# A change to a kernel

A Trainium2 kernel in raw Bass. Each change is traced through the code before it is run; then its result is given, and at the end why.

## The inputs

From the reference program:

~~~python
D_MODEL = 2048
BATCH = 1
SEQ = 256
DEPTH = 2
HEAD_DIM = 128
ROPE_THETA = 10000.0
NORM_EPS = 1e-6
A_HEADS = 8
A_WIDTH = A_HEADS * HEAD_DIM
DIL_CONFIGS = ((128, 1), (512, 4), (2048, 16))
B_HEADS = 4
B_VDIM = 2 * HEAD_DIM
B_WIDTH = B_HEADS * B_VDIM
Q_BLOCK = 128
C_HEADS = D_MODEL // HEAD_DIM
C_WIDTH = C_HEADS * HEAD_DIM
MOBA_BLOCK = 256
MOBA_TOPK = 3
MOBA_Q_CHUNK = 16
AB_IN = 3 * A_WIDTH + 3 * B_WIDTH + (A_WIDTH + B_WIDTH)
C_IN = 4 * C_WIDTH
N_AB = (DEPTH + 1) // 2
N_C = DEPTH // 2
DEPTH_2 = 1
GRID_W = 64
CTX_LEN = 256
EPS = 1e-6
D_SGU = D_MODEL // 4
SGU_HEADS = 4
SGU_HD = D_SGU // SGU_HEADS
SGU_CHUNK = 128
D_MLSTM = D_MODEL // 2
MLSTM_HEADS = 4
MLSTM_HD = D_MLSTM // MLSTM_HEADS
MLSTM_CHUNK = 128
QK_CONV = 3
D_POOL = D_MODEL // 4
POOL_WINDOWS = (2, 4, 8, 16)
POOL_GC = D_POOL // len(POOL_WINDOWS)
N_GATES = 2 * 2 * MLSTM_HEADS
OFF_U = 0
OFF_V = OFF_U + D_SGU
OFF_P = OFF_V + D_SGU
OFF_Q = OFF_P + D_POOL
OFF_O = OFF_Q + D_MLSTM
def setup_inputs(seed=0):
    out = dict(first_inputs(seed))
    for name, value in second_inputs(seed + 1).items():
        if name != "x":
            out[name + "_2"] = value
    return out
def setup_inputs(seed=0):
    import zlib
    import numpy as np
    out = dict(_drawn_inputs(seed))
    spreads = {}
    factors = {'norm_ab': 3.896,
     'subln_ab': 7.206,
     'norm_c': 8.0,
     'final_norm': 2.671,
     'ctx_2': 4.337,
     'c_ctx_2': 4.682,
     'ada_b_2': 2.958,
     'norm_mix_2': 4.111,
     'norm_ffn_2': 19.4,
     'sgu_norm_2': 8.0,
     'sgu_b_2': 4.645,
     'mlstm_norm_2': 41.325,
     'pool_scale_2': 3.379,
     'qk_conv_2': 3.021}
    for name, (base, spread) in spreads.items():
        noise = np.random.default_rng([zlib.crc32(name.encode()), seed]).standard_normal(out[name].shape)
        drawn = base * np.exp(spread * noise) if base else spread * noise
        out[name] = __import__('jax').numpy.asarray(drawn.astype(out[name].dtype))
    for name, factor in factors.items():
        out[name] = (out[name] * factor).astype(out[name].dtype)
    return out
~~~

## The kernel

This version passes the check below. Parts that the changes do not touch are left out, as marked.

~~~python
import math
from contextlib import ExitStack
import numpy as np
import concourse.bass as bass
from concourse import mybir
F32, F32R, BF16 = mybir.dt.float32, mybir.dt.float32r, mybir.dt.bfloat16
I32, U32 = mybir.dt.int32, mybir.dt.uint32
ALU, ACT, AX = mybir.AluOpType, mybir.ActivationFunctionType, mybir.AxisListType
P = 128
S = 256
T = S // P
D = 2048
K = D // P
HD = 128
EPS = 1e-6
NEG = -1e30
N = 512
KC = 2
Q = K // KC
RAW = 4
WS = 4
PRE = 4
GRID_W, WINDOWS = 64, (2, 4, 8, 16)
MH, MD = 4, 256
U_AT, V_AT, PL_AT, Q_AT, O_AT, K_AT, VM_AT, G_AT = 0, 512, 1024, 1536, 2560, 3584, 4608, 5632
PH, PK, NK = 8, 16, 128
DIL = ((128, 1), (512, 4), (2048, 16))
def shape_constants():
# ... lines 29 to 35 left out
    eye = np.eye(P, dtype=np.float32)
# ... lines 37 to 49 left out
def window_tables():
    rows, cols = S // GRID_W, GRID_W
# ... lines 52 to 61 left out
def kernel_body(nc, A, out):
    ctx = ExitStack()
    with ctx:
        BASE = 16512
        H_AT = BASE
        X_AT = H_AT + 65536
        XT_AT = X_AT + 16384
        RAW_AT = XT_AT + 32768
        WS_AT = RAW_AT + 32768
        C_AT = WS_AT + 32768
        cursor = [C_AT]
        def at(name, shape, offset, dt=F32):
            return nc.alloc_sbuf_tensor_at(name, shape, dt, offset=offset)
        def const(name, shape, dt=F32):
# ... lines 76 to 80 left out
        def sem(name):
            return ctx.enter_context(nc.semaphore(name))
        h = at("h", [P, T, 4 * D], H_AT)
        h_r = at("h_r", [P, T, 4 * D], H_AT, F32R)
        x = at("x", [P, T, D], X_AT)
        xt_hi = at("xt_hi", [P, K, S], XT_AT, F32R)
        xt_lo = at("xt_lo", [P, K, S], XT_AT + 16384, F32R)
        raw = at("raw", [P, RAW, KC, N], RAW_AT)
        w_hi = at("w_hi", [P, WS, N], WS_AT, F32R)
# ... lines 90 to 96 stand in the diff
        g_ab = const("g_ab", [P, K])
        g_c = const("g_c", [P, K])
        first_const = cursor[0]
        rope_cos = const("rope_cos_sb", [P, T, HD])
# ... lines 101 to 109 left out
        m_col = const("m_col", [P, 12, K])
# ... lines 111 to 114 left out
        mod = const("mod", [P, 3, K])
# ... lines 116 to 118 left out
        rot_at = cursor[0]
# ... lines 120 to 151 left out
        rows = {n: at(f"row_{n}", [MH, 2, S], XT_AT + 16384 + i * 2048) for i, n in enumerate(("i", "f", "b", "m", "a_true", "nm_true", "wk", "wp"))}
# ... lines 153 to 160 left out
        conv = [at(f"conv{i}", [P, S], WS_AT + 16640 + i * 1024) for i in range(2)]
        mlstm_g = at("mlstm_g", [P, 1024], WS_AT + 18688)
        square = at("square", [P, 1024], WS_AT + 22784)
        def state(d, hh, b):
            o = 5632 + (hh * 2 + b) * (MD + 1)
            return h[:, d, o:o + MD + 1]
        sgu_w = at("sgu_w_sb", [P, 4, P], WS_AT)
        sgu_g = at("sgu_g", [P, 512], WS_AT + 2048)
        pool_w = at("pool_w_sb", [P, 4, P], WS_AT + 4096)
# ... lines 170 to 178 stand in the diff
        pq_t = [at(f"pq_t{i}", [P, T, 4, P], H_AT + 24576 + i * 4096) for i in range(2)]
        less = [at(f"less{t}", [P, 4, NK], o) for t, o in ((0, WS_AT + 16384), (1, XT_AT + 26624))]
        cand = [at(f"cand{t}", [P, PH, 256], o) for t, o in ((0, WS_AT + 18432), (1, XT_AT + 2048))]
        less2 = [at(f"less2{t}", [P, 6, 256], o) for t, o in ((0, WS_AT + 26624), (1, XT_AT + 10240))]
        match = [at(f"match{t}", [P, PH * PK, 16], o) for t, o in ((0, WS_AT), (1, XT_AT + 16384))]
        top_v = at("top_v", [P, T, 16, 16], RAW_AT + 16384)
        top_i = at("top_i", [P, T, 16, 16], RAW_AT + 18432, U32)
        top_f = at("top_f", [P, T, 16, 16], RAW_AT + 20480)
        best_v = at("best_v", [P, T, PH, PK], RAW_AT + 22528)
# ... lines 188 to 194 left out
        count16 = at("count16_sb", [P, 16], RAW_AT + 30848)
        keys = at("keys", [P, 2, NK], RAW_AT + 31744)
# ... lines 197 to 200 left out
        count128 = const("count128_sb", [P, P])
# ... lines 202 to 222 left out
        bank = ctx.enter_context(nc.psum_tensor("bank", [P, 8, 512], F32))
        x_landed = [sem(f"x_landed{i}") for i in range(4)]
        eye_landed, c_landed, const_landed, aux_landed = (sem(n) for n in ("eye_landed", "c_landed", "const_landed", "aux_landed"))
        w_landed = [sem(f"w_landed{i}") for i in range(RAW)]
        out_stored = sem("out_stored")
        stage_done = sem("stage_done")
        passed, passed_pool = sem("passed"), sem("passed_pool")
        raw_used = sem("raw_used")
        hi_ready = sem("hi_ready")
        chunk_multiplied = sem("chunk_multiplied")
        ada_landed = [sem(f"ada_landed{i}") for i in range(2)]
        ada_used = sem("ada_used")
# ... lines 235 to 241 stand in the diff
            upd_weighed upd_multiplied upd_taken ml_weighted ml_scored ml_taken ml_mixed ml_exponent ml_exped ml_scaled
            mix_ready mix_multiplied mix_scaled mix_gelu mix_square out_root out_square full_ready part_copied part_rest part_low
            back_turned hf_stored pq_copied pq_turned keys_copied keys_scored gate_shifted gate_exped chosen chosen_turned
            rings_free half_spread halves_read placed one_hot weights_taken values_free indices_copied values_high values_split values_multiplied vw_high vw_low gelued wg_ready idx_ready mix_squared mix_varied mix_rooted z_weighed y_turned y_high y_low row_summed rows_cleared bias_row_landed row_multiplied x_scaled mod_ready gates_added decays_spread coefs_taken k_turned cols_taken"""
        (silu_done, acc_summed, row_taken, gates_multiplied, ml_a, ml_row, ml_exp, conv_turned, convolved, conv_silu, conv_scaled,
         upd_weighed, upd_multiplied, upd_taken, ml_weighted, ml_scored, ml_taken, ml_mixed, ml_exponent, ml_exped, ml_scaled,
         mix_ready, mix_multiplied, mix_scaled, mix_gelu, mix_square, out_root, out_square, full_ready, part_copied, part_rest, part_low,
         back_turned, hf_stored, pq_copied, pq_turned, keys_copied, keys_scored, gate_shifted, gate_exped, chosen, chosen_turned,
         rings_free, half_spread, halves_read, placed, one_hot, weights_taken, values_free, indices_copied, values_high, values_split, values_multiplied, vw_high, vw_low, gelued, wg_ready, idx_ready, mix_squared, mix_varied, mix_rooted, z_weighed, y_turned, y_high, y_low, row_summed, rows_cleared, bias_row_landed, row_multiplied, x_scaled, mod_ready, gates_added, decays_spread, coefs_taken, k_turned, cols_taken) = (sem(n) for n in names.split())
        rows_landed = [sem(f"rows_landed{i}") for i in range(4)]
        u_landed = [sem(f"u_landed{i}") for i in range(4)]
        v_landed = [sem(f"v_landed{i}") for i in range(4)]
        block = ctx.enter_context(nc.Block())
        plan = {}
# ... lines 256 to 265 left out
        weights.update(ctx=A["w_in_2"][0], lat=A["w_in_2"][0], mix_out=A["w_out_2"][0], wq=A["peer_wq_2"][0])
# ... lines 267 to 270 left out
        def end_of_stage(eng, who):
            stages[who] += 1
            eng.drain().then_inc(stage_done, 1)
            eng.wait_ge(stage_done, 3 * stages[who])
        def wide(ap, shape):
            return ap.broadcast_to(shape)
        def stream_sp(sp, g):
            w = weights[g["name"]].rearrange("(q k p) n -> q p k n", k=KC, p=P)
            def tile(n, dt):
                for q in range(Q):
                    c = g["c0"] + Q * n + q
                    sp.wait_ge(raw_used, KC * (c + 1))
                    sp.dma_start(raw[:, q % RAW, :, :], w[q][:, :, dt(n)]).then_inc(w_landed[q % RAW], 16)
# ... lines 284 to 293 left out
        def take_h(act, g, n, s):
            act.wait_ge(chunk_multiplied, PRE + g["c0"] * KC + K * (n + 1))
            act.sem_inc(passed, 1)
            for t in range(T):
                last = act.activation(h[:, t, bass.ds(n * N + g.get("to", 0), N)], bank[:, 2 * s + t, :], ACT.Copy)
            last.then_inc(evacuated, 1)
        def gemm_act(act, g, take=False):
            def tile(n, s, before=take):
                for kk in range(K):
                    if before and kk == WS:
                        take_h(act, g, n - 1, 1 - s)
                    q = kk // KC
                    if kk % KC == 0:
                        act.wait_ge(w_landed[q % RAW], 16 * (g["c0"] // RAW + Q // RAW * n + q // RAW + 1))
                    act.wait_ge(chunk_multiplied, PRE + g["c0"] * KC + K * n + kk - WS + 1)
                    act.activation(w_hi[:, kk % WS, :], raw[:, q % RAW, kk % KC, :], ACT.Copy).then_inc(hi_ready, 1)
            tile(0, 0, False)
            pairs_then_rest(act, g["n"], tile, 1)
            if take:
                take_h(act, g, g["n"] - 1, (g["n"] - 1) % 2)
                if g["n"] % 2:
                    act.sem_inc(evacuated, 1)
        def gemm_pe(pe, g):
            def tile(n, s):
                pe.wait_ge(evacuated, PRE + g["t0"] + n - 1)
                for kk in range(K):
                    pe.wait_ge(raw_used, RAW * KC + g["c0"] * KC + K * n + kk + 1)
                    for t in range(T):
                        o = bank[:, 2 * s + t, :]
                        a_hi, a_lo = xt_hi[:, kk, t * P:(t + 1) * P], xt_lo[:, kk, t * P:(t + 1) * P]
                        b_hi, b_lo = w_hi[:, kk % WS, :], w_lo[:, kk % WS, :]
# ... lines 325 to 327 left out
                    last.then_inc(chunk_multiplied, 1)
            pairs_then_rest(pe, g["n"], tile)
        def gemm_dve(dve, g, take=None):
            def evacuate(n, s):
                dve.wait_ge(chunk_multiplied, PRE + g["c0"] * KC + K * (n + 1))
                take(dve, n, s)
            def step(n, s, before=True):
                for kk in range(K):
                    dve.wait_ge(hi_ready, PRE + g["c0"] * KC + K * n + kk + 1)
                    dve.tensor_tensor(w_lo[:, kk % WS, :], raw[:, kk // KC % RAW, kk % KC, :],
                                      w_hi[:, kk % WS, :].bitcast(F32), ALU.subtract).then_inc(raw_used, 1)
# ... lines 339 to 344 left out
        GQ = K // 4
        NG = T * GQ
        def newton(dve, r, root, v, tmp):
            dve.reciprocal(r, root)
            dve.drain()
            dve.tensor_tensor(tmp, r, r, ALU.mult)
            dve.drain()
            dve.tensor_tensor(tmp, tmp, v, ALU.mult)
            dve.drain()
            dve.tensor_scalar(tmp, tmp, -0.5, 1.5, ALU.mult, ALU.add)
            dve.drain()
            dve.tensor_tensor(r, r, tmp, ALU.mult)
        def rstd_act(act, src, u):
            act.activation(xn[:, 0, :], src[:, 0, :], ACT.Square, accum_out=small[:, 0:1]).then_inc(act_step, 1)
            act.wait_ge(norm_step, PRE + 3 * u + 1)
            act.activation(small[:, 4:4 + T], small[:, 2:2 + T], ACT.Sqrt).then_inc(act_step, 1)
        def rstd_dve(dve, u, src):
            dve.tensor_tensor_reduce(xn[:, 1, :], src[:, 1, :], src[:, 1, :], 1.0, 0.0, ALU.mult, ALU.add, small[:, 1:2])
            dve.drain()
            dve.wait_ge(act_step, PRE + 2 * u + 1)
            dve.tensor_scalar(small[:, 2:2 + T], small[:, 0:T], 1.0 / D, EPS, ALU.mult, ALU.add).then_inc(norm_step, 1)
# ... lines 366 to 436 stand in the diff
                pe.wait_ge(evacuated, PRE + plan["ab_out"]["t0"] + i // 2 + 1)
            else:
                pe.wait_ge(x_landed[i // 2], 16)
            if i >= 2:
                pe.wait_ge(lo_written, PRE + NG * v + i - 1)
            for j in range(2):
                for t in range(T):
                    last = pe.transpose(bank[:, 4 + i % 2, (j * T + t) * P:(j * T + t + 1) * P],
                                        x[:, t, (2 * i + j) * P:(2 * i + j + 1) * P], eye[:, :])
            last.then_inc(blocks_turned, 1)
        def x_high_act(act, v, i):
            act.wait_ge(blocks_turned, PRE + NG * v + i + 1)
# ... lines 449 to 451 left out
            last.then_inc(hi_written, 1)
        def x_low_dve(dve, v, i):
            dve.wait_ge(hi_written, PRE + NG * v + i + 1)
# ... lines 455 to 458 left out
            last.then_inc(lo_written, 1)
        def layer_norm_pe(pe, v, s):
# ... lines 461 to 468 left out
            if s < K and s % 2 == 0:
                pe.wait_ge(lo_written, PRE + NG * v + s // 2 + 1)
        def layer_norm_act(act, v, s):
# ... lines 472 to 478 left out
            if s == 6:
                if v:
                    act.wait_ge(evacuated, PRE + plan["ab_out"]["t0"] + 4)
# ... lines 482 to 485 left out
                act.activation(h[:, 0, 6144:6144 + D], x[:, 0, :], ACT.Square, accum_out=small[:, 0:1]).then_inc(act_step, 1)
            if s == 13:
                act.wait_ge(norm_step, PRE + 3 * v + 1)
                act.activation(small[:, 4:4 + T], small[:, 2:2 + T], ACT.Sqrt).then_inc(act_step, 1)
            if s == K + WS:
                act.wait_ge(norm_step, PRE + 3 * v + 3)
        def layer_norm_dve(dve, v, s):
# ... lines 493 to 504 left out
            if s == 10:
                dve.wait_ge(act_step, PRE + 2 * v + 1)
                dve.tensor_scalar(small[:, 2:2 + T], small[:, 0:T], 1.0 / D, EPS, ALU.mult, ALU.add).then_inc(norm_step, 1)
# ... lines 508 to 511 left out
        def split_hi_act(act, g, s):
            q = s // KC
            if s % KC == 0:
                act.wait_ge(w_landed[q % RAW], 16 * (g["c0"] // RAW + q // RAW + 1))
            act.wait_ge(chunk_multiplied, PRE + g["c0"] * KC + s - WS + 1)
            act.activation(w_hi[:, s % WS, :], raw[:, q % RAW, s % KC, :], ACT.Copy).then_inc(hi_ready, 1)
        def split_lo_dve(dve, g, s):
            dve.wait_ge(hi_ready, PRE + g["c0"] * KC + s + 1)
            dve.tensor_tensor(w_lo[:, s % WS, :], raw[:, s // KC % RAW, s % KC, :],
                              w_hi[:, s % WS, :].bitcast(F32), ALU.subtract).then_inc(raw_used, 1)
        def multiply_pe(pe, g, s, n, kk, stationary):
            pe.wait_ge(raw_used, RAW * KC + g["c0"] * KC + s + 1)
            for t in range(T):
                o = bank[:, 2 * (n % 2) + t, :]
                a_hi, a_lo = stationary(kk, t)
                b_hi, b_lo = w_hi[:, s % WS, :], w_lo[:, s % WS, :]
                pe.matmul(o, a_hi, b_hi, start=kk == 0, stop=False, skip_group_check=True)
                pe.matmul(o, a_hi, b_lo, start=False, stop=False, skip_group_check=True)
                last = pe.matmul(o, a_lo, b_hi, start=False, stop=kk == K - 1, skip_group_check=True)
            last.then_inc(chunk_multiplied, 1)
        def xt_block(kk, t):
# ... lines 533 to 568 left out
        def modulate(dve, i, v, k, to, last=True):
# ... lines 570 to 649 left out
        def take_tile_act(act, L, n):
# ... lines 651 to 653 left out
            for t in range(T):
                last = act.activation(h[:, t, at_:at_ + N], bank[:, 2 * (n % 2) + t, :], ACT.Silu if n % 4 == 0 else ACT.Copy,
                                      scale=small[:, 6 + t:7 + t])
# ... lines 657 to 998 left out
        def sum_row_pe(pe, i):
            pe.wait_ge(bias_row_landed, 16 * (i - 1))
            pe.wait_ge(row_summed, i - 1)
            for c in range(4):
                last = pe.matmul(bank[:, 4 + c, :], ones[:, :], acc[i][:, c * 512:(c + 1) * 512], start=True, stop=True)
            last.then_inc(row_multiplied, 1)
        def take_row_act(act, i):
            act.wait_ge(row_multiplied, i + 1)
            act.activation(m_row[i][:, :].rearrange("p (c n) -> p c n", c=4), bank[:, 4:8, :], ACT.Copy).then_inc(row_taken, 1)
# ... lines 1008 to 1016 left out
        def block_high_act(act, v, g, scale, shift, high):
# ... lines 1018 to 1020 left out
            for j in range(4):
                k = g % GQ * 4 + j
                act.activation(xg[:, g % 2, j * P:(j + 1) * P], bank[:, 4 + g % 4, j * P:(j + 1) * P], ACT.Identity,
                               scale=scale[:, k:k + 1], bias=shift[:, k:k + 1])
# ... lines 1025 to 1253 left out
        def ctx_gates_pe(pe, t):
            if t == 0:
                pe.wait_ge(wg_ready, 2)
            for kk in range(K):
                a_hi, a_lo = ctx_block(kk, t)
# ... lines 1259 to 1278 left out
        def ctx_conv_dve(dve, i):
            src, dst = bank[:, 4 + i % 4, 0:S], conv_c[i % 2]
# ... lines 1281 to 1337 left out
        def gates_pe(pe, u):
            for t in range(T):
                for kk in range(K):
                    a_hi, a_lo = xt_hi[:, kk, t * P:(t + 1) * P], xt_lo[:, kk, t * P:(t + 1) * P]
# ... lines 1342 to 1364 left out
        def ml_rows_dve(dve, u):
            rows, r_, chunk = row_views(u)
# ... lines 1367 to 1419 left out
        def ml_rows_act(act, u, part):
            rows, r_, _ = row_views(u)
# ... lines 1422 to 1445 left out
        def conv_dve(dve, c0, out):
            for i, (_, _, _, b) in enumerate(conv_blocks(out)):
                src, dst = bank[:, i % 4, 0:S], conv[i % 2]
# ... lines 1449 to 1603 left out
        def mixers_act(act):
# ... lines 1605 to 1611 left out
            act.activation(small[:, 4:6], small[:, 2:4], ACT.Sqrt).then_inc(mix_gelu, 1)
# ... lines 1613 to 1636 left out
        def ml_out_act(act):
# ... lines 1638 to 1641 left out
            act.activation(small[:, 24:32], small[:, 16:24], ACT.Sqrt).then_inc(out_root, 1)
# ... lines 1643 to 1663 left out
        def mixed_column(kk):
            return U_AT + kk * P if kk < 4 else Q_AT + (kk - 4) * P if kk < 12 else PL_AT + (kk - 12) * P
        def take_gated(dve, n, s):
            for t in range(T):
                o = x[:, t, bass.ds(n * N, N)]
                b = bank[:, 2 * s + t, :]
                dve.drain()
                dve.tensor_tensor(gated[:, t, :], b, m_row[0][:, bass.ds(n * N, N)], ALU.mult)
# ... lines 1672 to 1757 stand in the diff
                    last = pe.transpose(bank[:, 4 + t, j * P:(j + 1) * P], h[:, t, kk * P:(kk + 1) * P], eye[:, :])
                last.then_inc(pq_turned, 1)
        def copy_pq_act(act, n):
            for t in range(T):
                act.wait_ge(pq_turned, T * n + t + 1)
# ... lines 1763 to 1782 stand in the diff
                dve.max(best[:, 0:8], values)
                yield
            dve.drain()
# ... lines 1786 to 1798 left out
        def key_lists(dve, n, t, js, left):
            dve.wait_ge(keys_copied, T * n + t + 1)
            return top16(dve, [(scores(n, t)[:, j, :], left[:, j, :], top_v[:, t, 4 * n + j, :], top_i[:, t, 4 * n + j, :]) for j in js])
        def best_keys(dve, n, t, half):
            for _ in key_lists(dve, n, t, (2, 3) if half else (0, 1), less[0]):
                pass
# ... lines 1805 to 1875 left out
        def choose_later_dve(dve):
            yield from key_lists(dve, WQ["n"] - 1, 1, range(4), less[1])
            yield from best_pairs(dve, 1, range(4))
            yield from best_pairs(dve, 1, range(4, PH))
            yield from name_experts(dve, 1)
        def gate_exp_act(act, t):
            act.wait_ge(gate_shifted, t + 1)
# ... lines 1883 to 1888 stand in the diff
            for i in range(2):
                last = pe.transpose(b[:, (2 + i) * P:(3 + i) * P], side[:, t, i, :], eye[:, :])
            last.then_inc(chosen_turned, 1)
# ... lines 1892 to 1952 left out
        def experts_act(act):
            def take(g, t, b):
                act.wait_ge(placed, PRE + 4 * g + 4)
                act.sem_inc(passed, 1)
                act.activation(placed_w[t][:, :, bass.ds(4 * g - t * P, 4)], bank[:, 4 + b, :].rearrange("p (j c) -> p c j", j=4),
                               ACT.Copy).then_inc(weights_taken, 1)
# ... lines 1959 to 2038 left out
        def values_act(act):
            def four(m, first):
                for j in range(4):
# ... lines 2042 to 2048 left out
                    for c in range(4):
                        act.wait_ge(values_multiplied, 2 * PRE + 4 * b + c - 3)
                        act.activation(w_hi[:, c, :], v_raw[j][:, c * N:(c + 1) * N], ACT.Copy).then_inc(values_high, 1)
            passes_of_blocks(act, four)
        def values_dve(dve):
            def four(m, first):
                for j in range(4):
# ... lines 2056 to 2063 left out
                    for c in range(4):
                        dve.wait_ge(values_high, PRE + 4 * b + c + 1)
                        dve.tensor_tensor(w_lo[:, c, :], v_raw[j][:, c * N:(c + 1) * N], w_hi[:, c, :].bitcast(F32), ALU.subtract).then_inc(values_split, 1)
# ... lines 2067 to 2074 left out
        def values_pe(pe):
            def four(m, first):
                for j in range(4):
                    b = 4 * m + j
                    pe.wait_ge(vw_low, PRE + b + 1)
                    for c in range(4):
                        pe.wait_ge(values_split, PRE + 4 * b + c + 1)
                        for t in range(T):
                            o = bank[:, 4 * t + c, :]
                            a_hi, a_lo = vw_hi[:, j % 2, t * P:(t + 1) * P], vw_lo[:, j % 2, t * P:(t + 1) * P]
# ... lines 2085 to 2089 left out
        def pe_program(pe):
            pe.sem_inc(chunk_multiplied, PRE)
# ... lines 2092 to 2110 left out
            unit_pe(pe, 0)
            end_of_stage(pe, "pe")
            update_pe(pe, 16, 0)
            end_of_stage(pe, "pe")
# ... lines 2115 to 2129 stand in the diff
            end_of_stage(pe, "pe")
            values_pe(pe)
            end_of_stage(pe, "pe")
            end_of_stage(pe, "pe")
        def act_program(act):
            for s_ in (hi_ready, act_step, hi_written, qk_copied, exped, p_copied, gelued, weights_taken, values_high, vw_high):
                act.sem_inc(s_, PRE)
            act.dma_start(eye[:, :], A["eye"]).then_inc(eye_landed, 16)
            act.dma_start(g_ab[:, :], A["norm_ab"]).then_inc(eye_landed, 16)
# ... lines 2139 to 2143 left out
            for dst, src in ((sgu_w, "sgu_w_2"), (pool_w, "pool_w_2")):
                act.dma_start(dst[:, :, :], A[src]).then_inc(aux_landed, 16)
            act.dma_start(windows[:, :, :, :], A["windows"]).then_inc(aux_landed, 16)
            act.dma_start(sgu_g[:, :], A["sgu_norm_2"].partition_broadcast(P)).then_inc(aux_landed, 16)
            act.dma_start(pool_g[:, :], A["pool_scale_2"].partition_broadcast(P)).then_inc(aux_landed, 16)
# ... lines 2149 to 2154 left out
            act.dma_start(mlstm_g[:, :], A["mlstm_norm_2"].partition_broadcast(P)).then_inc(aux_landed, 16)
# ... lines 2156 to 2158 left out
            end_of_stage(act, "act")
            update_act(act, 16, 0)
            end_of_stage(act, "act")
            unit_act(act, 1)
# ... lines 2163 to 2182 stand in the diff
            end_of_stage(act, "act")
            act.dma_start(last_w[:, :], A["norm_final_2"].partition_broadcast(P)).then_inc(aux_landed, 16)
            rstd_act(act, x, 6)
            end_of_stage(act, "act")
        def dve_program(dve):
            dve.sem_inc(raw_used, RAW * KC)
            dve.sem_inc(halves_read, 2 * PRE)
            for s_ in (evacuated, norm_step, lo_written, roped, shifted, weighed, mix_taken, one_hot, values_split, vw_low, ada_used):
# ... lines 2191 to 2212 left out
            end_of_stage(dve, "dve")
            update_dve(dve, 16, 0)
            end_of_stage(dve, "dve")
            unit_dve(dve, 1)
# ... lines 2217 to 2223 stand in the diff
                n, kk = s // K, s % K
                split_lo_dve(dve, g, s)
                if n and kk == WS - 1:
                    dve.wait_ge(chunk_multiplied, PRE + g["c0"] * KC + K * n)
                    take_gated(dve, n - 1, (n - 1) % 2)
                if s % 5 == 1 and s < 60:
                    modulate(dve, 84 + s // 5, 0, 4 + s // 5, 3)
# ... lines 2231 to 2242 stand in the diff
            experts_dve(dve)
            end_of_stage(dve, "dve")
            dve.sem_inc(values_free, 1)
            values_dve(dve)
            end_of_stage(dve, "dve")
            rstd_dve(dve, 6, x)
# ... lines 2249 to 2252 left out
        aux_ready, aux_summed, ctx_landed, keys_landed = (sem(n) for n in ("aux_ready", "aux_summed", "ctx_landed", "keys_landed"))
# ... lines 2254 to 2302 left out
def kernel(**inputs):
# ... lines 2304 to 2307 left out
    A = {k: nc.dram_tensor(f"in_{k}", v.shape, mybir.dt.from_np(v.dtype), kind="ExternalInput").ap() for k, v in arrays.items()}
# ... lines 2309 to 2312 left out
~~~

## The check

Each version is built for the chip and then run in the instruction-level simulator with its race detector on. The run must end, and the outputs must be finite and agree with the reference within bounds. A version can fail by a data race, a semaphore race, a deadlock, NaN or inf, wrong values, a read of memory that it has not written, or a refusal by the build. The simulator fills memory that was never written with NaN and refuses most reads of bytes that still belong to an earlier tile.

## Change 1, to the kernel above

~~~diff
--- before.py
+++ after.py
@@ -90,7 +90,6 @@
         w_lo = at("w_lo", [P, WS, N], WS_AT + 8192, F32R)
         ada_ring = at("ada_ring", [P, 2, D], RAW_AT + 16384)
         xn = at("xn", [P, T, D], WS_AT)
-        xf = at("xf", [P, 2, 4 * P], H_AT + 8192)
         eye = const("eye_sb", [P, P])
         ones = const("ones", [P, P])
         small = const("small", [P, 64])
@@ -170,9 +169,11 @@
         pool_g = at("pool_g", [P, 512], WS_AT + 6144)
         windows = at("windows_sb", [P, T, 4, S], WS_AT + 8192)
         pooled = [at(f"pooled{i}", [P, S], WS_AT + 16384 + i * 1024) for i in range(4)]
-        full = at("full", [P, K, S], H_AT + 8192)
+        full = at("full", [P, K, S], first_const)
+        diag = at("diag", [P, T, P], rot_at)
+        junk = at("junk", [P, T, N], WS_AT + 28672)
         parts = at("parts", [P, T, 3, D], H_AT + 40960, BF16)
-        rest = at("rest", [P, 2, 512], WS_AT)
+        rest = at("rest", [P, 2, 512], RAW_AT + 24576)
         hf_rows = nc.dram_tensor("hf_rows", (3, S, D), BF16, kind="Internal").ap()
         key_s = [at(f"key_s{t}", [P, 16, NK], H_AT + 8192 + t * 8192) for t in range(T)]
         key_tail = at("key_tail", [P, 4, NK], XT_AT)
@@ -235,7 +236,7 @@
         evacuated = sem("evacuated")
         norm_step, act_step = sem("norm_step"), sem("act_step")
         blocks_turned, hi_written, lo_written = sem("blocks_turned"), sem("hi_written"), sem("lo_written")
-        second_ready, part_scaled = sem("second_ready"), sem("part_scaled")
+        second_ready = sem("second_ready")
         roped, qk_turned, qk_copied, scored, shifted = sem("roped"), sem("qk_turned"), sem("qk_copied"), sem("scored"), sem("shifted")
         exped, weighed, p_turned, p_copied, mixed, mix_taken = (sem(n) for n in ("exped", "weighed", "p_turned", "p_copied", "mixed", "mix_taken"))
         names = """silu_done acc_summed row_taken gates_multiplied ml_a ml_row ml_exp conv_turned convolved conv_silu conv_scaled
@@ -366,71 +367,27 @@
             dve.wait_ge(act_step, PRE + 2 * u + 2)
             newton(dve, small[:, 6:6 + T], small[:, 4:4 + T], small[:, 2:2 + T], small[:, 62:62 + T])
             dve.drain().then_inc(norm_step, 1)
-        def normalise_dve(dve, u, src):
-            rstd_dve(dve, u, src)
-            dve.tensor_scalar(xn[:, 0, :], src[:, 0, :], small[:, 6:7], None, ALU.mult).then_inc(norm_step, 1)
-        def normalise_act(act, src, u):
-            rstd_act(act, src, u)
-            act.wait_ge(norm_step, PRE + 3 * u + 2)
-            act.activation(xn[:, 1, :], src[:, 1, :], ACT.Copy, scale=small[:, 7:8]).then_inc(second_ready, 1)
-        def turn_pe(pe, v, src, rows, column=lambda kk: kk * P):
-            if rows:
-                pe.wait_ge(norm_step, rows)
-            ring = 3 if rows else 4
+        def turn_pe(pe, v, src, column):
             for g in range(NG):
                 t = g // GQ
-                if g >= ring:
-                    pe.wait_ge(lo_written, PRE + NG * v + g - ring + 1)
-                if g == GQ and rows:
-                    pe.wait_ge(second_ready, {5: 5}[v])
+                if g >= 4:
+                    pe.wait_ge(lo_written, PRE + NG * v + g - 3)
                 for j in range(4):
                     kk = (g % GQ) * 4 + j
-                    o = bank[:, g % 3 + 4 * (j // 2), j % 2 * P:(j % 2 + 1) * P] if rows else bank[:, g % 4, j * P:(j + 1) * P]
-                    last = pe.transpose(o, src[:, t, column(kk):column(kk) + P], eye[:, :])
+                    last = pe.transpose(bank[:, g % 4, j * P:(j + 1) * P], src[:, t, column(kk):column(kk) + P], eye[:, :])
                 last.then_inc(blocks_turned, 1)
         def group(xt, g):
             return xt[:, (g % GQ) * 4:(g % GQ) * 4 + 4, (g // GQ) * P:(g // GQ + 1) * P]
         def turned(g):
             return bank[:, g % 4, :].rearrange("p (k n) -> p k n", k=4)
-        def turn_act(act, v, scaled):
+        def turn_act(act, v):
             for g in range(NG):
                 act.wait_ge(blocks_turned, PRE + NG * v + g + 1)
-                src = turned(g)
-                if scaled:
-                    (scale, shift), s0 = scaled
-                    if g >= 2:
-                        act.wait_ge(lo_written, PRE + NG * v + g - 1)
-                    for j in range(2):
-                        k = g % GQ * 4 + j
-                        act.activation(xf[:, g % 2, j * P:(j + 1) * P], bank[:, g % 3, j * P:(j + 1) * P], ACT.Identity,
-                                       scale=scale[:, k:k + 1], bias=0.0 if shift is None else shift[:, k:k + 1])
-                    act.drain()
-                    act.wait_ge(part_scaled, s0 + g + 1)
-                    src = xf[:, g % 2, :].rearrange("p (k n) -> p k n", k=4)
-                act.activation(group(xt_hi, g), src, ACT.Copy).then_inc(hi_written, 1)
-        def turn_dve(dve, v, scaled):
-            def low(g):
-                src = xf[:, g % 2, :].rearrange("p (k n) -> p k n", k=4) if scaled else turned(g)
+                act.activation(group(xt_hi, g), turned(g), ACT.Copy).then_inc(hi_written, 1)
+        def turn_dve(dve, v):
+            for g in range(NG):
                 dve.wait_ge(hi_written, PRE + NG * v + g + 1)
-                dve.tensor_tensor(group(xt_lo, g), src, group(xt_hi, g).bitcast(F32), ALU.subtract).then_inc(lo_written, 1)
-            for g in range(NG):
-                if scaled:
-                    (scale, shift), s0 = scaled
-                    f = xf[:, g % 2, 2 * P:].rearrange("p (k n) -> p k n", k=2)
-                    c = slice(g % GQ * 4 + 2, g % GQ * 4 + 4)
-                    dve.drain()
-                    dve.wait_ge(blocks_turned, PRE + NG * v + g + 1)
-                    last = dve.tensor_tensor(f, bank[:, 4 + g % 3, 0:2 * P].rearrange("p (k n) -> p k n", k=2), wide(scale[:, c].unsqueeze(2), [P, 2, P]), ALU.mult)
-                    if shift is not None:
-                        dve.drain()
-                        last = dve.tensor_tensor(f, f, wide(shift[:, c].unsqueeze(2), [P, 2, P]), ALU.add)
-                    last.then_inc(part_scaled, 1)
-                    if g:
-                        low(g - 1)
-                else:
-                    low(g)
-            if scaled:
-                low(NG - 1)
+                dve.tensor_tensor(group(xt_lo, g), turned(g), group(xt_hi, g).bitcast(F32), ALU.subtract).then_inc(lo_written, 1)
         LATE = (38, 42, 46, 50, 55, 59)
         def x_turn_pe(pe, v, i):
             if v:
@@ -1672,86 +1629,163 @@
                 dve.drain()
                 last = dve.tensor_tensor(o, gated[:, t, :], o, ALU.add)
             last.then_inc(evacuated, 1)
-        def hf_dve(dve):
-            dve.tensor_tensor(full[:, :, :], xt_hi[:, :, :].bitcast(F32), xt_lo[:, :, :].bitcast(F32), ALU.add)
-            dve.drain().then_inc(full_ready, 1)
-            for g in range(NG):
-                t, c = g // GQ, slice((g % GQ) * 512, (g % GQ) * 512 + 512)
-                dve.wait_ge(part_copied, 2 * g + 1)
-                dve.tensor_tensor(rest[:, g % 2, :], bank[:, g % 4, :], parts[:, t, 0, c], ALU.subtract).then_inc(part_rest, 1)
-                dve.wait_ge(part_copied, 2 * g + 2)
-                dve.tensor_tensor(parts[:, t, 2, c], rest[:, g % 2, :], parts[:, t, 1, c], ALU.subtract).then_inc(part_low, 1)
-        def hf_act(act):
-            for g in range(NG):
-                t, c = g // GQ, slice((g % GQ) * 512, (g % GQ) * 512 + 512)
-                act.wait_ge(back_turned, g + 1)
-                act.activation(parts[:, t, 0, c], bank[:, g % 4, :], ACT.Copy).then_inc(part_copied, 1)
-                act.wait_ge(part_rest, g + 1)
-                act.activation(parts[:, t, 1, c], rest[:, g % 2, :], ACT.Copy).then_inc(part_copied, 1)
+        def mix_gemm_act(act):
+            g = plan["mix_out"]
+            for s in range(4 * K):
+                n, kk = s // K, s % K
+                if n and kk == 9:
+                    square_tile_act(act, n - 1)
+                if s == 60:
+                    act.activation(small[:, 58:59], ones[:, 0:1], ACT.Sqrt)
+                split_hi_act(act, g, s)
+            act.wait_ge(ada_used, PRE + 96)
+            for dst, src in ((keys, "peer_keys_2"), (count16, "count16")):
+                act.dma_start(dst[:, :] if len(dst.shape) == 2 else dst[:, :, :], A[src]).then_inc(keys_landed, 16)
+            square_tile_act(act, 3)
+        def square_tile_act(act, n):
+            act.wait_ge(evacuated, PRE + plan["mix_out"]["t0"] + n + 1)
+            act.drain()
+            for t in range(T):
+                last = act.activation(junk[:, t, :], x[:, t, n * N:(n + 1) * N], ACT.Square, accum_out=small[:, 16 + 4 * t + n:17 + 4 * t + n])
+            if n == 3:
+                last.then_inc(act_step, 1)
+                act.wait_ge(norm_step, PRE + 16)
+                act.activation(small[:, 4:4 + T], small[:, 2:2 + T], ACT.Sqrt).then_inc(act_step, 1)
+        def ffn_rms_dve(dve):
+            dve.wait_ge(act_step, PRE + 11)
+            dve.tensor_reduce(small[:, 0:T], small[:, 16:24].rearrange("p (t n) -> p t n", t=T), AX.X, ALU.add)
+            dve.drain()
+            dve.tensor_scalar(small[:, 2:2 + T], small[:, 0:T], 1.0 / D, EPS, ALU.mult, ALU.add).then_inc(norm_step, 1)
+            dve.wait_ge(act_step, PRE + 12)
+            newton(dve, small[:, 6:6 + T], small[:, 4:4 + T], small[:, 2:2 + T], small[:, 62:62 + T])
+            dve.drain()
+            for t in range(T):
+                last = dve.tensor_scalar(diag[:, t, :], eye[:, :], small[:, 6 + t:7 + t], None, ALU.mult)
+            last.then_inc(norm_step, 2)
+        def ffn_turn_pe(pe, i):
+            if i == 0:
+                pe.wait_ge(norm_step, PRE + 18)
+            if i >= 2:
+                pe.wait_ge(lo_written, PRE + NG * 5 + i - 1)
+            for j in range(2):
+                for t in range(T):
+                    last = pe.matmul(bank[:, 4 + i % 2, (j * T + t) * P:(j * T + t + 1) * P],
+                                     x[:, t, (2 * i + j) * P:(2 * i + j + 1) * P], diag[:, t, :], start=True, stop=True)
+            last.then_inc(blocks_turned, 1)
+        def ffn_high_act(act, i):
+            act.wait_ge(blocks_turned, PRE + NG * 5 + i + 1)
+            for j in range(2):
+                k = 2 * i + j
+                act.activation(full[:, k, :], bank[:, 4 + i % 2, j * S:(j + 1) * S], ACT.Identity, scale=mod[:, 2, k:k + 1], bias=m_col[:, 3, k:k + 1])
+            act.drain()
+            act.activation(xt_hi[:, 2 * i:2 * i + 2, :], full[:, 2 * i:2 * i + 2, :], ACT.Copy).then_inc(hi_written, 1)
+        def ffn_low_dve(dve, i):
+            dve.wait_ge(hi_written, PRE + NG * 5 + i + 1)
+            dve.tensor_tensor(xt_lo[:, 2 * i:2 * i + 2, :], full[:, 2 * i:2 * i + 2, :], xt_hi[:, 2 * i:2 * i + 2, :].bitcast(F32),
+                              ALU.subtract).then_inc(lo_written, 1)
+        def part_columns(g):
+            return g // GQ, slice((g % GQ) * 512, (g % GQ) * 512 + 512)
+        def part_turn_pe(pe, g):
+            t = g // GQ
+            if g >= 2:
+                pe.wait_ge(part_rest, g - 1)
+            for j in range(4):
+                last = pe.transpose(bank[:, 6 + g % 2, j * P:(j + 1) * P], full[:, (g % GQ) * 4 + j, t * P:(t + 1) * P], eye[:, :])
+            last.then_inc(back_turned, 1)
+        def part_high_act(act, g):
+            t, c = part_columns(g)
+            act.wait_ge(back_turned, g + 1)
+            act.activation(parts[:, t, 0, c], bank[:, 6 + g % 2, :], ACT.Copy).then_inc(part_copied, 1)
+        def part_rest_dve(dve, g):
+            t, c = part_columns(g)
+            dve.wait_ge(part_copied, 2 * g + 1)
+            dve.tensor_tensor(rest[:, g % 2, :], bank[:, 6 + g % 2, :], parts[:, t, 0, c], ALU.subtract).then_inc(part_rest, 1)
+        def part_middle_act(act, g):
+            t, c = part_columns(g)
+            act.wait_ge(part_rest, g + 1)
+            act.activation(parts[:, t, 1, c], rest[:, g % 2, :], ACT.Copy).then_inc(part_copied, 1)
+        def part_low_dve(dve, g):
+            t, c = part_columns(g)
+            dve.wait_ge(part_copied, 2 * g + 2)
+            dve.tensor_tensor(parts[:, t, 2, c], rest[:, g % 2, :], parts[:, t, 1, c], ALU.subtract).then_inc(part_low, 1)
+        def store_parts_act(act):
             act.wait_ge(part_low, NG)
             for i in range(3):
                 act.dma_start(hf_rows[i].rearrange("(t p) d -> p t d", p=P), parts[:, :, i, :]).then_inc(hf_stored, 16)
-        def hf_pe(pe):
-            pe.wait_ge(full_ready, 1)
-            for g in range(NG):
-                t = g // GQ
-                if g >= 4:
-                    pe.wait_ge(part_low, g - 3)
-                for j in range(4):
-                    last = pe.transpose(bank[:, g % 4, j * P:(j + 1) * P], full[:, (g % GQ) * 4 + j, t * P:(t + 1) * P], eye[:, :])
-                last.then_inc(back_turned, 1)
+            act.dma_start(count128[:, :], A["count128"]).then_inc(keys_landed, 16)
         WQ = plan["wq"]
+        PART_AT = 18
         def wq_pe(pe):
-            for n in range(WQ["n"]):
-                pe.wait_ge(evacuated, PRE + WQ["t0"] + n - 1)
-                for kk in range(K):
-                    if n and kk == 2:
-                        keys_turn_pe(pe, n - 1)
-                    if n and kk == 5:
-                        keys_score_pe(pe, n - 1)
-                    pe.wait_ge(raw_used, RAW * KC + WQ["c0"] * KC + K * n + kk + 1)
-                    for t in range(T):
-                        o = bank[:, 2 * (n % 2) + t, :]
-                        a_hi, a_lo = xt_hi[:, kk, t * P:(t + 1) * P], xt_lo[:, kk, t * P:(t + 1) * P]
-                        b_hi, b_lo = w_hi[:, kk % WS, :], w_lo[:, kk % WS, :]
-                        pe.matmul(o, a_hi, b_hi, start=kk == 0, stop=False)
-                        pe.matmul(o, a_hi, b_lo, start=False, stop=False)
-                        last = pe.matmul(o, a_lo, b_hi, start=False, stop=kk == K - 1)
-                    last.then_inc(chunk_multiplied, 1)
+            ffn_turn_pe(pe, 0)
+            ffn_turn_pe(pe, 1)
+            for s in range(4 * K):
+                n, kk = s // K, s % K
+                if kk == 0:
+                    pe.wait_ge(evacuated, PRE + WQ["t0"] + n - 1)
+                if s % 2 == 0 and s <= 10:
+                    ffn_turn_pe(pe, s // 2 + 2)
+                if s < K and s % 2 == 0:
+                    pe.wait_ge(lo_written, PRE + NG * 5 + s // 2 + 1)
+                if n and kk == 2:
+                    keys_turn_pe(pe, n - 1)
+                if n and kk == 5:
+                    keys_score_pe(pe, n - 1)
+                if PART_AT <= s < PART_AT + 4 * NG and (s - PART_AT) % 4 == 0:
+                    part_turn_pe(pe, (s - PART_AT) // 4)
+                multiply_pe(pe, WQ, s, n, kk, xt_block)
             keys_turn_pe(pe, WQ["n"] - 1)
             keys_score_pe(pe, WQ["n"] - 1)
+            pe.wait_ge(keys_copied, T * WQ["n"])
+            pe.wait_ge(part_rest, NG)
+            sum_row_pe(pe, 3)
         def wq_act(act):
-            for n in range(WQ["n"]):
-                for kk in range(K):
-                    if n and kk == WS:
-                        take_h(act, WQ, n - 1, (n - 1) % 2)
-                    if n and kk == 7:
-                        copy_pq_act(act, n - 1)
-                    if n and kk == 11:
-                        copy_keys_act(act, n - 1)
-                    q = kk // KC
-                    if kk % KC == 0:
-                        act.wait_ge(w_landed[q % RAW], 16 * (WQ["c0"] // RAW + Q // RAW * n + q // RAW + 1))
-                    act.wait_ge(chunk_multiplied, PRE + WQ["c0"] * KC + K * n + kk - WS + 1)
-                    act.activation(w_hi[:, kk % WS, :], raw[:, q % RAW, kk % KC, :], ACT.Copy).then_inc(hi_ready, 1)
+            for s in range(4 * K):
+                n, kk = s // K, s % K
+                if s == 0:
+                    ffn_high_act(act, 0)
+                if s % 2 == 0 and s <= 12:
+                    ffn_high_act(act, s // 2 + 1)
+                if n and kk == WS:
+                    take_h(act, WQ, n - 1, (n - 1) % 2)
+                if n and kk == 7:
+                    copy_pq_act(act, n - 1)
+                if n and kk == 11:
+                    copy_keys_act(act, n - 1)
+                g = (s - PART_AT - 5) // 4
+                if 0 <= g < NG and (s - PART_AT) % 4 == 1:
+                    part_high_act(act, g)
+                if 0 <= g < NG and (s - PART_AT) % 4 == 3:
+                    part_middle_act(act, g)
+                if s == PART_AT + 4 * NG + 8:
+                    store_parts_act(act)
+                split_hi_act(act, WQ, s)
             take_h(act, WQ, WQ["n"] - 1, (WQ["n"] - 1) % 2)
             copy_pq_act(act, WQ["n"] - 1)
             copy_keys_act(act, WQ["n"] - 1)
+            take_row_act(act, 1)
         def wq_dve(dve):
-            dve.wait_ge(keys_landed, 48)
-            for n in range(WQ["n"]):
-                for kk in range(K):
-                    dve.wait_ge(hi_ready, PRE + WQ["c0"] * KC + K * n + kk + 1)
-                    dve.tensor_tensor(w_lo[:, kk % WS, :], raw[:, kk // KC % RAW, kk % KC, :],
-                                      w_hi[:, kk % WS, :].bitcast(F32), ALU.subtract).then_inc(raw_used, 1)
-                    if n > 1 and kk in (2, 5):
-                        best_keys(dve, n - 2, 1, kk == 5)
-                    if n and kk in (12, 15):
-                        best_keys(dve, n - 1, 0, kk == 15)
+            for s in range(4 * K):
+                n, kk = s // K, s % K
+                if s == K:
+                    dve.wait_ge(keys_landed, 32)
+                if s == 0:
+                    ffn_low_dve(dve, 0)
+                if s % 2 == 0 and s <= 12:
+                    ffn_low_dve(dve, s // 2 + 1)
+                g = (s - PART_AT - 6) // 4
+                if 0 <= g < NG and (s - PART_AT) % 4 == 2:
+                    part_rest_dve(dve, g)
+                if 0 <= g < NG and (s - PART_AT) % 4 == 0:
+                    part_low_dve(dve, g)
+                split_lo_dve(dve, WQ, s)
+                if n > 1 and kk in (2, 5):
+                    best_keys(dve, n - 2, 1, kk == 5)
+                if n and kk in (12, 15):
+                    best_keys(dve, n - 1, 0, kk == 15)
         def keys_turn_pe(pe, n):
             pe.wait_ge(evacuated, PRE + WQ["t0"] + n + 1)
             if n:
-                pe.wait_ge(pq_copied, T * n)
+                pe.wait_ge(keys_copied, T * n)
             for t in range(T):
                 for j in range(4):
                     kk = 4 * n + j
@@ -1763,20 +1797,18 @@
                 act.activation(pq_t[n % 2][:, t, :, :], bank[:, 4 + t, :].rearrange("p (k n) -> p k n", k=4), ACT.Copy).then_inc(pq_copied, 1)
         def keys_score_pe(pe, n):
             if n == 0:
-                pe.wait_ge(keys_landed, 48)
+                pe.wait_ge(keys_landed, 32)
             for t in range(T):
                 pe.wait_ge(pq_copied, T * n + t + 1)
-                if n:
-                    pe.wait_ge(keys_copied, T * (n - 1) + t + 1)
                 for j in range(4):
-                    last = pe.matmul(bank[:, 6 + t, j * P:(j + 1) * P], pq_t[n % 2][:, t, j, :], keys[:, j % 2, :], start=True, stop=True)
+                    last = pe.matmul(bank[:, 4 + t, j * P:(j + 1) * P], pq_t[n % 2][:, t, j, :], keys[:, j % 2, :], start=True, stop=True)
                 last.then_inc(keys_scored, 1)
         def scores(n, t):
             return key_tail[:, :, :] if (n, t) == (3, 1) else key_s[t][:, 4 * n:4 * n + 4, :]
         def copy_keys_act(act, n):
             for t in range(T):
                 act.wait_ge(keys_scored, T * n + t + 1)
-                act.activation(scores(n, t), bank[:, 6 + t, :].rearrange("p (k n) -> p k n", k=4), ACT.Copy).then_inc(keys_copied, 1)
+                act.activation(scores(n, t), bank[:, 4 + t, :].rearrange("p (k n) -> p k n", k=4), ACT.Copy).then_inc(keys_copied, 1)
         def top16(dve, lists):
             dve.drain()
             for values, left, best, where in lists:
@@ -1883,6 +1915,8 @@
             act.activation(gate_f[:, t, :], gate_f[:, t, :], ACT.Exp).then_inc(gate_exped, 1)
         def choose_turn_pe(pe, t):
             pe.wait_ge(chosen, t + 1)
+            if t == 0:
+                pe.wait_ge(row_taken, 2)
             b = bank[:, 6 + t, :]
             pe.transpose(b[:, 0:P], expert_f[:, t, :], eye[:, :])
             pe.transpose(b[:, P:2 * P], gate_f[:, t, :], eye[:, :])
@@ -2115,15 +2149,9 @@
             unit_pe(pe, 1)
             end_of_stage(pe, "pe")
             end_of_stage(pe, "pe")
-            turn_pe(pe, 4, h, 0, mixed_column)
+            turn_pe(pe, 4, h, mixed_column)
             end_of_stage(pe, "pe")
             gemm_pe(pe, plan["mix_out"])
-            end_of_stage(pe, "pe")
-            turn_pe(pe, 5, xn, PRE + 18)
-            end_of_stage(pe, "pe")
-            hf_pe(pe)
-            sum_row_pe(pe, 3)
-            end_of_stage(pe, "pe")
             wq_pe(pe)
             choose_turn_pe(pe, 0)
             experts_pe(pe)
@@ -2163,20 +2191,12 @@
             end_of_stage(act, "act")
             ml_out_act(act)
             end_of_stage(act, "act")
-            turn_act(act, 4, None)
+            turn_act(act, 4)
             end_of_stage(act, "act")
-            gemm_act(act, plan["mix_out"])
-            end_of_stage(act, "act")
-            normalise_act(act, x, 5)
-            turn_act(act, 5, ((mod[:, 2, :], m_col[:, 3, :]), 0))
-            end_of_stage(act, "act")
-            hf_act(act)
-            take_row_act(act, 1)
-            end_of_stage(act, "act")
-            for dst, src in ((keys, "peer_keys_2"), (count16, "count16"), (count128, "count128")):
-                act.dma_start(dst[:, :] if len(dst.shape) == 2 else dst[:, :, :], A[src]).then_inc(keys_landed, 16)
+            mix_gemm_act(act)
             wq_act(act)
             gate_exp_act(act, 0)
+            act.wait_ge(keys_landed, 48)
             experts_act(act)
             end_of_stage(act, "act")
             values_act(act)
@@ -2217,7 +2237,7 @@
             end_of_stage(dve, "dve")
             ml_out_dve(dve)
             end_of_stage(dve, "dve")
-            turn_dve(dve, 4, None)
+            turn_dve(dve, 4)
             end_of_stage(dve, "dve")
             g = plan["mix_out"]
             for s in range(4 * K):
@@ -2231,12 +2251,7 @@
             dve.drain().then_inc(row_summed, 1)
             dve.wait_ge(chunk_multiplied, PRE + g["c0"] * KC + K * 4)
             take_gated(dve, 3, 1)
-            end_of_stage(dve, "dve")
-            normalise_dve(dve, 5, x)
-            turn_dve(dve, 5, ((mod[:, 2, :], m_col[:, 3, :]), 0))
-            end_of_stage(dve, "dve")
-            hf_dve(dve)
-            end_of_stage(dve, "dve")
+            ffn_rms_dve(dve)
             wq_dve(dve)
             choose_dve(dve)
             dve.sem_inc(rings_free, 1)
~~~

### Trace

1. The hunks, in order.
 - `xf` is removed.
 - `full` (16·256·4 = 16384 B) moves to `first_const`, `rest` (4096 B) to RAW_AT+24576. New are `diag` (1024 B at `rot_at`) and `junk` (4096 B at WS_AT+28672).
 - `part_scaled` goes.
 - `normalise_*` and the scaled branches of `turn_*` go.
 - `hf_*` is replaced by `mix_gemm_act`, `square_tile_act`, `ffn_rms_dve`, `ffn_turn_pe/high/low` (banks 4, 5) and `part_*` (banks 6, 7). `wq_*` interleaves them.
 - Key turns and scores share banks 4+t. The `keys_landed` waits become 32.
 - `choose_turn_pe` waits `row_taken` 2.
 - Three `end_of_stage` calls leave each engine program. ACT waits `keys_landed` 48 before `experts_act`.

2. Stage barriers. PE loses three (after `gemm_pe`, `turn_pe 5`, `sum_row_pe`), ACT three and DVE three. `eng.wait_ge(stage_done, 3 * stages[who])` stays balanced. Whether the SP program waits on `stage_done` is left out.

3. Norm counts. After u=4, `act_step` is PRE+10 and `norm_step` PRE+15. The last Square gives `act_step` 11, DVE gives `norm_step` 16, Sqrt gives 12, and the diag write adds 2, making 18. PE waits PRE+18. The later `rstd_*` with u=6 expects 13 and 19, which follow. `then_inc(norm_step, 2)` is an unusual increment; the Trainium skill's overview gives 1 as the compute step. The amount still reaches the waited value exactly, and the printed code uses larger amounts only in `sem_inc`.

4. Square tiles. At s=25 ACT waits `evacuated` t0+1, supplied by `take_gated(0)` at DVE s=19, which needs only 16 multiplied chunks. At s=57 it needs tile 2, supplied at DVE s=51. Tile 3 follows DVE's final `take_gated`. No later `take_gated` call touches those `x` columns. Accumulator columns 16+4t+n fill 16..23, and DVE reduces them as (t n) after `act_step` 11. `dve.drain()` stands before each dependent small operation, including the use of `small[:, 6+t]` as a scalar.

5. Does `diag` give the right value? `matmul(out, x block, diag)` forms x.T @ diag: rows are model columns, columns are tokens, each scaled by its own rstd. All operands are F32 in SBUF. Output offset (j·2+t)·128 matches ACT's read `j * S`. The scale `mod[:, 2, k]` and bias `m_col[:, 3, k]` are the pair used before.

6. Banks 4 and 5 in the turns. PE issues i=0, 1, then i=2 at s=0 after `lo_written` PRE+41, which means block 0 has left bank 4. ACT runs high 0, 1 at s=0 and high 7 at s=12; DVE matches. PE's turn 7 at s=10 needs low 5, done at DVE s=8. PE's multiply at s=14 needs low 7, done at DVE s=12, which needs only earlier splits and the turn at PE s=10. No cycle. `full` is written, then `act.drain()`, then read; `hi_written` orders DVE.

7. Is `xt_hi` still read by the mix multiply when `ffn_high_act(0)` writes it? PE's first turn is behind all mix multiplies in its in-order stream, and ACT waits on `blocks_turned`. That closes it. Banks 0/1 for wq tile 0 wait `evacuated` t0−1, mix tile 2 taken.

8. Part schedule, PART_AT=18. PE turns g=0 at s=18, g=1 at 22, g=7 at 46. ACT high: s=23 (g=0), 27, ..., 51 (g=7); middle: 25, 29, ..., 53. DVE rest: 24, ..., 52; low: 26, ..., 54. `part_copied` alternates high/middle, so 2g+1 and 2g+2 name the right increments. At s=26 PE waits `part_rest` 1 before rewriting bank 6; high 0 and rest 0 have read it by then. `rest` slot g%2 is rewritten by DVE after its own low of g−2, which waited for ACT's middle. The store at ACT s=58 waits `part_low` 8, from DVE s=54.

9. Can PE's key waits lock? At s=18 `keys_turn_pe(0)` waits for `take_h` at ACT s=20. ACT reaches it with 16 chunks multiplied. At s=21 PE waits `pq_copied`, done at ACT s=23 before `part_high_act(0)`, needing 19 chunks; 21 exist. At s=34 the turn needs ACT s=36, whose preceding `part_high_act(3)` at 35 needs PE s=30. At s=50 it needs ACT s=52, behind high 7 at 51 and PE s=46. All precede.

10. Shared banks 4+t for turn and score. Score t waits `pq_copied` T·n+t+1, so the turned block has been read; the next turn waits `keys_copied` T·n. The first turn at s=18 follows the `lo_written` wait at s=14 for both banks. `sum_row_pe(3)` needs banks 4..7: `keys_copied` 8 and `part_rest` 8 cover both pairs. Bank 6 is then reused only after `row_taken` 2.

11. DMA counts. `keys` and `count16` give 32. `count128` is issued at ACT s=58, after `part_low` 8, which DVE reaches after its 32-wait at s=16; ACT has also passed `copy_keys_act(0)`, behind PE's 32-wait. No early share of the third DMA can satisfy either. Readers of `count128` need 48; ACT has that wait before `experts_act`. The lines that build the one-hot are left out, so where `count128` is read is not shown.

12. Memory. `raw` ends at RAW_AT+16384. `rest` and `keys` (RAW_AT+31744) lie in the second `ada_ring` slot; twelve `modulate` calls, 84 to 95, end at s=56, and `act.wait_ge(ada_used, PRE + 96)` orders the DMA writes. `best_v` ends at +23552, below `rest`. `junk` lies inside later `less2[0]`, above `w_lo`. `key_s` (H+8192..24576) no longer overlaps `full`; `parts` starts at H+40960, above t=1's query columns at 32768..40960.

13. Left open: the spans between `first_const` and `m_col`, and where `acc[3]` and `gated` sit. `full` must end before `m_col`/`mod`, and `acc[3]` must survive wq because `sum_row_pe(3)` moved to its end. Earlier simultaneous use already kept `acc[3]` off H+8192..24576 and `parts`; the rest is not printed. The late load of `count128` fits an overlay on `full`, and the `part_low` wait orders that.

14. Weighing. Every printed count, bank reuse and interleave closes. The riskiest new access is the bank 6/7 rewrite by the part turns beside the multiplies, closed by `pe.wait_ge(part_rest, g - 1)`. Remaining risk is in unprinted placements and the `count128` reader, where a race or wrong values would be the form. The forecast is a pass.

Verdict before the run: it passes the check (chance of passing: 75 in 100).

### Result

The version passed the check. It also gave the right result on a Trainium2 chip.

## Why change 1 passed

A near version failed with a data race:

~~~text
RaceCondition: Single-core race (core 0)
WRITE(keys_190) without proper synchronization with prior op WRITE(ada_ring_57) that updates ada_landed1 to 688, but this WRITE only waited on ada_landed1 >= 672. Both are SDMA packets (numbered per (queue, engine) ring, over the whole run, in the order their producers registered them): prior is packets on SWDGE queue 0 (qPoolDynamic) engines 0,1,2,3,4,5,6,7,8,9,10,11,12,13,14,15 (#99 on engine 0); current is packets on HWDGE queue of Activation (qActDynamicHW) engines 0,1,2,3,4,5,6,7,8,9,10,11,12,13,14,15 (#16 on engine 0): different DMA queues, and nothing but a waited semaphore orders packe [cut]
[cut]
~~~

From that version to this one:

~~~diff
--- before.py
+++ after.py
@@ -172,5 +172,5 @@
         full = at("full", [P, K, S], first_const)
         diag = at("diag", [P, T, P], rot_at)
-        junk = at("junk", [P, N], WS_AT + 28672)
+        junk = at("junk", [P, T, N], WS_AT + 28672)
         parts = at("parts", [P, T, 3, D], H_AT + 40960, BF16)
         rest = at("rest", [P, 2, 512], RAW_AT + 24576)
@@ -1639,9 +1639,13 @@
                     act.activation(small[:, 58:59], ones[:, 0:1], ACT.Sqrt)
                 split_hi_act(act, g, s)
+            act.wait_ge(ada_used, PRE + 96)
+            for dst, src in ((keys, "peer_keys_2"), (count16, "count16")):
+                act.dma_start(dst[:, :] if len(dst.shape) == 2 else dst[:, :, :], A[src]).then_inc(keys_landed, 16)
             square_tile_act(act, 3)
         def square_tile_act(act, n):
             act.wait_ge(evacuated, PRE + plan["mix_out"]["t0"] + n + 1)
-            for t in range(T):
-                last = act.activation(junk[:, :], x[:, t, n * N:(n + 1) * N], ACT.Square, accum_out=small[:, 16 + 4 * t + n:17 + 4 * t + n])
+            act.drain()
+            for t in range(T):
+                last = act.activation(junk[:, t, :], x[:, t, n * N:(n + 1) * N], ACT.Square, accum_out=small[:, 16 + 4 * t + n:17 + 4 * t + n])
             if n == 3:
                 last.then_inc(act_step, 1)
@@ -1761,7 +1765,8 @@
             take_row_act(act, 1)
         def wq_dve(dve):
-            dve.wait_ge(keys_landed, 32)
             for s in range(4 * K):
                 n, kk = s // K, s % K
+                if s == K:
+                    dve.wait_ge(keys_landed, 32)
                 if s == 0:
                     ffn_low_dve(dve, 0)
@@ -2189,6 +2194,4 @@
             turn_act(act, 4)
             end_of_stage(act, "act")
-            for dst, src in ((keys, "peer_keys_2"), (count16, "count16")):
-                act.dma_start(dst[:, :] if len(dst.shape) == 2 else dst[:, :, :], A[src]).then_inc(keys_landed, 16)
             mix_gemm_act(act)
             wq_act(act)
~~~

The easiest place to break was the `keys` load. `ada_ring` is `[P, 2, D]` F32 at `RAW_AT + 16384`, so its second slot spans +24576 to +32768. `keys` takes +31744 to +32768 and `count16` starts at +30848, both inside that slot. During `mix_out`, DVE still runs `modulate` 84 to 95 (s = 1, 6, ..., 56, twelve calls), each likely consuming one ring load.

The near version issued both DMAs before `mix_gemm_act(act)`. Its message reports `WRITE(keys_190)` against `WRITE(ada_ring_57)`: the ring write brings `ada_landed1` to 688 (43 loads, likely update 85), while only 672 (42 loads) had been waited for. The preceding stage barrier therefore covered updates through 83 only. The two writes ran on different DMA queues.

This version puts `act.wait_ge(ada_used, PRE + 96)` after the 64 splits and directly before the two DMAs. With `PRE` preloaded, that value likely means all 96 updates have been consumed, so every ring load has landed; the increment itself is in left-out lines. The deciding rule is in the message and in the Trainium skill's DMA page: a waited completion semaphore, here reached through DVE's own wait, orders two DMAs on different DMA queues; issue order does not.

The trace in hindsight. The forecast was right. Step 12 decided it: it placed `keys` in the second ring slot, counted twelve updates ending at s=56 and quoted the `ada_used` wait.

Step 3 is false in "the printed code uses larger amounts only in `sem_inc`": DMA increments such as `.then_inc(w_landed[q % RAW], 16)` add 16 through `then_inc`.

Step 14 named the bank 6/7 rewrite as riskiest, whereas the near version failed on the ring overlay that step 12 had closed. Steps 2, 11 and 13 rested on left-out lines: the SP program, the reader of `count128`, and the placement of `acc[3]`, `gated`, `m_col` and `mod`. The pass settles those doubts for this version.

To carry over. When a DMA into bytes overlaid on a streaming ring is issued in a stage that still consumes the ring, check that its issuing engine waits for the consumer's final count, not only for the previous stage's barrier.
